# A change to a kernel

A Trainium2 kernel in raw Bass. Each change is traced through the code before it is run; then its result is given, and at the end why.

## The inputs

From the reference program:

~~~python
D_MODEL = 1024
BATCH = 1
SEQ = 1024
DEPTH = 1
SB_HEADS = 16
SB_HEAD_DIM = 64
SB_WIDTH = SB_HEADS * SB_HEAD_DIM
SB_BLOCK = 128
GLA_HEADS = 4
GLA_KEY_WIDTH = D_MODEL // 2
GLA_VALUE_WIDTH = D_MODEL
GLA_DK = GLA_KEY_WIDTH // GLA_HEADS
GLA_DV = GLA_VALUE_WIDTH // GLA_HEADS
GLA_GATE_RANK = 16
GLA_GATE_TAU = 16.0
GLA_CHUNK = 64
D_FF = -(-8 * D_MODEL // (3 * 256)) * 256
RMS_EPS = 1e-6
IN_SIZES = (SB_WIDTH, SB_WIDTH, SB_WIDTH,
            GLA_KEY_WIDTH, GLA_KEY_WIDTH, GLA_VALUE_WIDTH, GLA_VALUE_WIDTH, GLA_GATE_RANK,
            D_MODEL, D_MODEL)
IN_WIDTH = sum(IN_SIZES)
kernel_name = "hybrid_stickbreak_gla_gated_block"
_drawn_inputs = setup_inputs
def setup_inputs(seed: int = 0) -> dict:
    key = jax.random.key(seed)
    ks = jax.random.split(key, 16)
    f32 = jnp.float32
    nrm = lambda k, shape, fan_in: jax.random.normal(k, shape, f32) * (fan_in ** -0.5)
    gain = lambda k, shape: 1.0 + 0.02 * jax.random.normal(k, shape, f32)
    return {
        "x": jax.random.normal(ks[0], (BATCH, SEQ, D_MODEL), f32),
        "norm1_g": gain(ks[1], (DEPTH, D_MODEL)),
        "w_in": nrm(ks[2], (DEPTH, D_MODEL, IN_WIDTH), D_MODEL),
        "sb_q_norm_g": gain(ks[3], (DEPTH, SB_HEAD_DIM)),
        "sb_k_norm_g": gain(ks[4], (DEPTH, SB_HEAD_DIM)),
        "gla_gate_w2": nrm(ks[5], (DEPTH, GLA_GATE_RANK, GLA_KEY_WIDTH), GLA_GATE_RANK),
        "gla_gate_b": 0.1 * jax.random.normal(ks[6], (DEPTH, GLA_KEY_WIDTH), f32),
        "gla_out_norm_g": gain(ks[7], (DEPTH, GLA_DV)),
        "w_branch_sb": nrm(ks[8], (DEPTH, SB_WIDTH, D_MODEL), SB_WIDTH),
        "w_branch_gla": nrm(ks[9], (DEPTH, GLA_VALUE_WIDTH, D_MODEL), GLA_VALUE_WIDTH),
        "w_out": nrm(ks[10], (DEPTH, D_MODEL, D_MODEL), D_MODEL),
        "norm2_g": gain(ks[11], (DEPTH, D_MODEL)),
        "w_ffn_gate": nrm(ks[12], (DEPTH, D_MODEL, D_FF), D_MODEL),
        "w_ffn_up": nrm(ks[13], (DEPTH, D_MODEL, D_FF), D_MODEL),
        "w_ffn_down": nrm(ks[14], (DEPTH, D_FF, D_MODEL), D_FF),
    }
def setup_inputs(seed=0):
    import zlib
    import numpy as np
    out = dict(_drawn_inputs(seed))
    spreads = {}
    factors = {'norm1_g': 3.243,
     'sb_q_norm_g': 22.578,
     'sb_k_norm_g': 29.11,
     'gla_gate_b': 3.792,
     'gla_out_norm_g': 8.0,
     'norm2_g': 11.349}
    for name, (base, spread) in spreads.items():
        noise = np.random.default_rng([zlib.crc32(name.encode()), seed]).standard_normal(out[name].shape)
        drawn = base * np.exp(spread * noise) if base else spread * noise
        out[name] = __import__('jax').numpy.asarray(drawn.astype(out[name].dtype))
    for name, factor in factors.items():
        out[name] = (out[name] * factor).astype(out[name].dtype)
    return out
~~~

## The kernel

This version passes the check below. Parts that the changes do not touch are left out, as marked.

~~~python
from contextlib import ExitStack
import numpy as np
import concourse.bass as bass
from concourse import mybir
F32 = mybir.dt.float32
F32R = mybir.dt.float32r
I32 = mybir.dt.int32
BF16 = mybir.dt.bfloat16
ALU = mybir.AluOpType
ACT = mybir.ActivationFunctionType
AX_X = mybir.AxisListType.X
ds = bass.ds
P = 128
S = 1024
D = 1024
KT = D // P
TT = S // P
HALF = 512
NH = S // HALF
EPS = 1e-6
SB_HEADS, SB_DH = 16, 64
# ... lines 22 to 26 left out
TAU = 16.0
# ... lines 28 to 31 left out
def need(eng, sem, value):
    if isinstance(value, int) and value <= 0:
        return
    eng.wait_ge(sem, value)
class Chain:
    def __init__(self, eng, sem):
        self.eng, self.sem, self.base, self.n = eng, sem, 0, 0
# ... lines 39 to 48 left out
class Weights:
    def __init__(self, nc, ctx, name, ring):
        self.nc, self.ring, self.base = nc, ring, 0
        sb = lambda n, dt: ctx.enter_context(nc.sbuf_tensor(f"{name}_{n}", [P, ring, D], dt))
        sem = lambda n: ctx.enter_context(nc.semaphore(f"{name}_{n}"))
        self.ones = ctx.enter_context(nc.sbuf_tensor(f"{name}_ones", [P, 64], F32))
# ... lines 55 to 58 left out
    def prime_pool(self, pool):
        self.nc.gpsimd.memset(self.ones[:], 1.0).then_inc(self.rounded, 1)
        pool.wait_ge(self.rounded, 1)
        pool.sem_inc(self.ready, self.ring)
# ... lines 63 to 72 left out
    def split(self, pool, lot, step, done=None):
# ... lines 74 to 79 left out
        self.nc.gpsimd.tensor_scalar(hi[:, 64:D], raw[:, 64:D], 1.0, 0.0, ALU.mult, ALU.add).then_inc(self.rounded, 1)
        pool.wait_ge(self.rounded, self.base + lot + step + 2)
        for at in (slice(0, D // 2), slice(D // 2, D)):
# ... lines 83 to 90 left out
def project_part(nc, acc, wt, xt, half, part, parts):
    (w_hi, w_lo), (x_hi, x_lo) = wt, xt
    steps = [(a, b, k) for a, b in ((w_hi, x_hi), (w_hi, x_lo), (w_lo, x_hi)) for k in range(KT)]
    per = len(steps) // parts
    ins = None
    for n in range(part * per, (part + 1) * per):
        a, b, k = steps[n]
        ins = nc.tensor.matmul(acc, a[:, k, :], b[:, k, half * HALF:(half + 1) * HALF],
                               start=(n == 0), stop=(n == len(steps) - 1))
    return ins
def constants(nc, ctx):
    sb = lambda n, shape, dt: ctx.enter_context(nc.sbuf_tensor(n, shape, dt))
    c = {
        "ident": sb("ident", [P, P], F32), "ident_b": sb("ident_b", [P, P], BF16),
# ... lines 105 to 128 left out
    for _ in range(3):
        rsqrt_newton(nc, chain, ms, y, u)
def norm_transposed(nc, c, name, src, x, g_all, ssq, gain, hT, W, following):
# ... lines 132 to 135 left out
    with ExitStack() as ctx:
        sb = lambda n, shape, dt=F32: ctx.enter_context(nc.sbuf_tensor(f"{name}_{n}", shape, dt))
        sem = lambda n: ctx.enter_context(nc.semaphore(f"{name}_{n}"))
# ... lines 139 to 141 left out
        bank = [ctx.enter_context(nc.psum_tensor(f"{name}_t{i}", [P, 4, P], F32)) for i in range(BANKS)]
# ... lines 143 to 147 left out
        t_done = sem("t_done")
# ... lines 149 to 153 left out
        with nc.Block() as block:
            @block.sync
            def _(sp):
# ... lines 157 to 163 left out
            def _(act):
# ... lines 165 to 170 left out
                def high(i):
                    for half in range(2):
                        act.wait_ge(t_done, 2 * i + half + 1)
                        nc.scalar.copy(block_of(h_hi, i, half), bank[(2 * i + half) % BANKS][:]).then_inc(hi_done, 1)
# ... lines 175 to 184 left out
            def _(pool):
# ... lines 186 to 190 left out
            def _(dve):
                chain = Chain(dve, dve_step)
                dve.sem_inc(lo_done, BANKS)
# ... lines 194 to 199 left out
                def scale(i):
# ... lines 201 to 204 left out
                def low(i):
                    for half in range(2):
                        dve.wait_ge(hi_done, 2 * i + half + 1)
                        nc.vector.tensor_tensor(block_of(h_lo, i, half), bank[(2 * i + half) % BANKS][:],
                                                block_of(h_hi, i, half), ALU.subtract).then_inc(lo_done, 1)
# ... lines 210 to 218 left out
            def _(pe):
                pe.wait_ge(const_made, CONSTANTS)
                for i in range(TT):
                    pe.wait_ge(xg_ready, i + 1)
                    for half in range(2):
# ... lines 224 to 227 left out
                            ins = nc.tensor.transpose(bank[u][:, q, :], xg[:, i, k * P:(k + 1) * P], c["ident"][:])
                        ins.then_inc(t_done, 1)
SLOTS = 32
SCORE_SLOT = [0, 1, 2, 3, 4, 5, 6, 7, 9, 11, 12, 13, 14, 15, 16, 17]
SCORE_STEPS = [(hh, tb) for hh in range(2) for tb in range(TT)]
WEIGHT_STEPS = [(hh, g, j) for hh in range(2) for g in range(NH) for j in range(4 * g + 4)]
WEIGHT_SLOT = list(range(6, 10)) + list(range(11, 31))
NSC, NWT = len(SCORE_STEPS), len(WEIGHT_STEPS)
# ... lines 236 to 247 left out
BRANCH_SLOT = 22
BRANCH_TILES = 6
BRANCH_RING = 3
# ... lines 251 to 257 stand in the diff
        ps = lambda n, shape: ctx.enter_context(nc.psum_tensor(f"sb_{n}", shape, F32))
        sem = lambda n: ctx.enter_context(nc.semaphore(f"sb_{n}"))
        qs = [sb(f"qs{e}", [P, S], F32R) for e in range(2)]
        kh = [sb(f"kh{e}", [P, S], F32R) for e in range(2)]
        kl = [sb(f"kl{e}", [P, S], F32R) for e in range(2)]
        k_new = sb("k_new", [P, S], F32)
        q_st = sb("q_st", [P, 2, S], F32R)
        k_st = sb("k_st", [P, 2, S], F32R)
        sq = sb("sq", [P, NH, HALF], F32)
        gains = sb("gains", [P, 2], F32)
        ms = sb("ms", [P, 2, TT * 2], F32)
# ... lines 269 to 279 stand in the diff
        o_low = sb("o_low", [SB_DH, HALF], F32)
        og = sb("og", [P, BRANCH_RING, S], F32)
        G = [ps(f"g{h}", [P, HALF]) for h in range(NH)]
        Z = [z0, ps("z1", [P, S])]
        T = ps("t", [P, HALF])
        O = ps("o", [P, HALF])
        g_loaded, gains_made = sem("g_loaded"), sem("gains_made")
        g_done = [sem(f"g_done{h}") for h in range(NH)]
        g_free = [sem(f"g_free{h}") for h in range(NH)]
        sq_ready = sem("sq_ready")
        k_rs_ready = sem("k_rs_ready")
        q_scale_ready = sem("q_scale_ready")
        q_high, k_high = sem("q_high"), sem("k_high")
        split_done = sem("split_done")
# ... lines 294 to 302 stand in the diff
        vt_done = sem("vt_done")
        v_high = sem("v_high")
        v_ready = sem("v_ready")
        av_done = sem("av_done")
        o_free = sem("o_free")
# ... lines 308 to 312 left out
        g_uses = lambda it: 7 + 7 * it
        t_uses = lambda it: NWT * it
        def rows_used(it, e, tb):
            before = WEIGHT_STEPS.index((0, tb // 4, tb)) + 1
            return t_uses(it) + before + (NWT if e == 1 else NWT // 2)
# ... lines 318 to 325 left out
        with nc.Block() as block:
            @block.sync
            def _(sp):
# ... lines 329 to 346 left out
                def send_gate(half, use, row):
                    sp.wait_ge(g_free[half], use + 2)
# ... lines 349 to 352 left out
                def send_o(it):
                    sp.wait_ge(o_free, 4 * it + 5)
                    sp.dma_start(osb_t[ds(it * P, P), :], ot[:]).then_inc(ot_out, 16)
# ... lines 356 to 382 left out
                sp.wait_ge(z_done, NSC * PAIRS)
# ... lines 384 to 391 left out
            @block.gpsimd
            def _(pool):
                W.split(pool, 0, 1)
# ... lines 395 to 409 stand in the diff
                    else:
                        splits = {0: (5, 0), 10: (6, 1), 19: (7, 3), 25: (8, 6)}
                    for s in range(SLOTS):
# ... lines 413 to 420 stand in the diff
                pe.sem_inc(av_done, 2)
                pe.sem_inc(t_done, NWT)
                def fill(it_units, step, eighth, use):
# ... lines 424 to 426 left out
                    if part == 0:
                        pe.wait_ge(g_free[half], use + 1)
# ... lines 429 to 431 left out
                def mean_squares(prep, x, half, use):
                    pe.wait_ge(sq_ready, 4 * prep + 2 * x + half + 1)
                    pe.wait_ge(g_free[half], use + 1)
# ... lines 435 to 438 left out
                def spread_k_rs(prep, half, use):
                    pe.wait_ge(k_rs_ready, prep + 1)
                    pe.wait_ge(g_free[half], use + 1)
                    for t in range(TT // 2):
                        ins = nc.tensor.transpose(G[half][:, t * P:(t + 1) * P], k_rs[:, half * (TT // 2) + t, :],
                                                  c["ident"][:])
                    ins.then_inc(g_done[half], 1)
# ... lines 446 to 452 stand in the diff
                        fill(0, step, eighth, (0, 2, 5)[step])
                    if step < 2:
                        for half in range(NH):
# ... lines 456 to 461 left out
                for eighth in range(8):
                    fill(0, 3, eighth, 6)
                def scores(it, n):
# ... lines 465 to 471 stand in the diff
                    q = qs[e][:, tb * P:(tb + 1) * P]
                    for a in range(0, width, HALF):
                        b = min(a + HALF, (width + 255) // 256 * 256)
                        nc.tensor.matmul(z[:, a:b], q, kh[e][:, a:b], start=True, stop=False)
                        nc.tensor.matmul(z[:, a:b], q, kl[e][:, a:b], start=False, stop=(b < width))
                    nc.tensor.matmul(z[:, width - P:width], c["ident_b"][:], c["not_before"][:],
                                     start=False, stop=True).then_inc(z_done, 1)
                def transposes(it, m, last):
                    e, g, j = WEIGHT_STEPS[m]
# ... lines 481 to 487 stand in the diff
                    for tb in range(first, 4 * g + 4):
                        ins = nc.tensor.transpose(bank[:, (tb - 4 * g) * P:(tb - 4 * g + 1) * P],
                                                  rows[g][:, tb - 4 * g, j * P:(j + 1) * P], c["ident"][:])
                    ins.then_inc(t_done, 1)
                def weigh(it, m):
                    e, g, j = WEIGHT_STEPS[m]
                    a = max(j - 4 * g, 0) * P
                    if j == 0:
                        pe.wait_ge(o_free, 4 * it + 2 * e + g + 1)
                    pe.wait_ge(lo_ready, t_uses(it) + m + 2)
# ... lines 498 to 504 left out
                        both()
                        nc.tensor.matmul(o, v[:, j, e, 0], lo, start=False, stop=False).then_inc(av_done, 1)
# ... lines 507 to 513 stand in the diff
                        at = slice(half * HALF, (half + 1) * HALF)
                        for n, (wp, xp) in enumerate(((0, 0), (0, 1), (1, 0))):
                            nc.tensor.matmul(Z[0][:, at], w[wp][:, k, :], hT[xp][:, k, at],
                                             start=(k == 0 and n == 0), stop=False)
                def body(it, last):
                    for s in range(SLOTS):
# ... lines 520 to 526 stand in the diff
                        if not last and s in MS_SLOT and s not in MS_AFTER:
                            squares(MS_SLOT.index(s))
                        if not last and s in SPREAD_SLOT and s not in SPREAD_AFTER:
                            spread(SPREAD_SLOT.index(s))
                        at = LAST_FILL.index(s) if last and s in LAST_FILL else s
# ... lines 532 to 538 stand in the diff
                        if not last and s in SPREAD_AFTER:
                            spread(SPREAD_SLOT.index(s))
                        if done is not None:
                            weigh(it, done)
                        if last and 0 <= s - BRANCH_SLOT < BRANCH_TILES:
# ... lines 544 to 556 stand in the diff
                    nc.scalar.activation(sq[:, half, :], G[half][:], ACT.Square, scale=SB_DH ** -0.5).then_inc(sq_ready, 1)
                def high_q(prep, half):
                    need(act, stacked, 16 * STACKS * prep)
                    nc.scalar.copy(q_st[:, 0, half * HALF:(half + 1) * HALF], G[half][:]).then_inc(q_high, 1)
                def high_k(prep, half, use):
                    act.wait_ge(g_free[half], use + 2)
# ... lines 563 to 571 stand in the diff
                        act.wait_ge(av_done, used)
                    nc.scalar.copy(v[:, 4 * part:4 * part + 4, :, 0, :], v_block(part)).then_inc(v_high, 1)
                def gate(n_done, half, use):
                    act.wait_ge(g_done[half], use + 1)
                    act.wait_ge(gs_out, 16 * (NH * n_done + 1))
                    nc.scalar.activation(sq[:, half, :], G[half][:], ACT.Sigmoid).then_inc(g_free[half], 1)
                for half in range(NH):
                    square(half, 0)
                for half in range(NH):
                    square(half, 2)
                    high_q(0, half)
# ... lines 583 to 589 stand in the diff
                    gate(0, half, 6)
                def sigmoids(it, n):
                    e, tb = SCORE_STEPS[n]
# ... lines 593 to 604 stand in the diff
                    act.wait_ge(t_done, t_uses(it) + m + 1 + NWT)
                    act.wait_ge(av_done, NWT * it + m + 1)
                    nc.scalar.copy(wt_hi[:, m % 2, a:HALF], weight_bank(m, last)[:, a:HALF]).then_inc(hi_ready, 1)
                def copy_o(it, e, g):
                    m = WEIGHT_STEPS.index((e, g, 4 * g + 3))
                    act.wait_ge(av_done, 2 + NWT * it + m + 1)
                    nc.scalar.copy(o_low[:], O[SB_DH:P, :]).then_inc(half_copied, 1)
                def branch_high(i):
                    act.wait_ge(og_in[i % BRANCH_RING], 16 * (i // BRANCH_RING + 1))
                    nc.scalar.copy(hT[0][:, i, :], og[:, i % BRANCH_RING, :]).then_inc(og_high, 1)
                def body(it, last):
                    for s in range(SLOTS):
# ... lines 617 to 621 left out
                        if not last:
                            if s in (4, 8):
                                if s == 4:
                                    act.wait_ge(gs_out, 16 * (NH * (it + 1) + 1))
                                square(s // 4 - 1, g_uses(it))
                            if s in (12, 16):
                                square(s // 4 - 3, g_uses(it) + 2)
                                high_q(it + 1, s // 4 - 3)
# ... lines 630 to 636 stand in the diff
                                gate(it + 1, 0, g_uses(it) + 6)
                        elif s - 1 in LAST_FILL[3::4]:
                            i = LAST_FILL[3::4].index(s - 1)
                            gate(PAIRS + i // 2, i % 2, g_uses(it) + i // 2)
# ... lines 641 to 644 left out
                    if not last:
                        high_v(it + 1, 1, NWT * (it + 1) + 2)
                        gate(it + 1, 1, g_uses(it) + 6)
                rounds(act, PAIRS, body)
# ... lines 649 to 658 stand in the diff
                def copy_k(prep, half, use):
                    dve.wait_ge(sq_ready, 4 * prep + half + 1)
                    nc.vector.tensor_copy(k_new[:, half * HALF:(half + 1) * HALF], G[half][:]
                                          ).then_inc(g_free[half], 1)
                def low_q(prep, half):
                    dve.wait_ge(q_high, NH * prep + half + 1)
                    at = slice(half * HALF, (half + 1) * HALF)
                    nc.vector.tensor_tensor(q_st[:, 1, at], G[half][:], q_st[:, 0, at], ALU.subtract
                                            ).then_inc(g_free[half], 1)
                def copy_ms(x, half, use):
                    dve.wait_ge(g_done[half], use + 1)
                    nc.vector.tensor_reduce(ms[:, x, TT * half:TT * (half + 1)],
                                            G[half][:].rearrange("p (h d) -> p h d", d=SB_DH), AX_X, ALU.add
                                            ).then_inc(g_free[half], 1)
                def k_root(prep, use, part):
                    if part == 0:
                        chain.enter(SB_CHAIN * prep)
                        for half in range(NH):
                            dve.wait_ge(g_free[half], use + 2)
                        chain.link(nc.vector.tensor_scalar(ms[:, 0, :], ms[:, 0, :], EPS, None, ALU.add))
                        rsqrt_guess(nc, chain, ms[:, 0, :], rms[:, 0, :])
                    rsqrt_newton(nc, chain, ms[:, 0, :], rms[:, 0, :], tmp[:])
                def repeat_k_rs():
                    nc.vector.tensor_copy(k_rs[:].rearrange("p t (e d) -> p (t e) d", e=2),
                                          rms[:, 0, :, None].to_broadcast([P, TT * 2, SB_DH])).then_inc(k_rs_ready, 1)
                def q_root(use):
                    for half in range(NH):
# ... lines 686 to 695 stand in the diff
                    at = slice(half * HALF, (half + 1) * HALF)
                    nc.vector.scalar_tensor_tensor(k_new[:, at], k_new[:, at], gains[:, 0:1], G[half][:],
                                                   ALU.mult, ALU.mult).then_inc(g_free[half], 1)
                def low_k(prep, half):
                    dve.wait_ge(k_high, NH * prep + half + 1)
                    at = slice(half * HALF, (half + 1) * HALF)
                    nc.vector.tensor_tensor(k_st[:, 1, at], k_new[:, at], k_st[:, 0, at], ALU.subtract
                                            ).then_inc(split_done, 1)
                def sum_o(it, e, g):
                    dve.wait_ge(half_copied, 4 * it + 2 * e + g + 1)
# ... lines 706 to 713 stand in the diff
                    nc.vector.tensor_tensor(at[1], v_block(part), at[0], ALU.subtract).then_inc(v_ready, 1)
                for half in range(NH):
                    copy_k(0, half, 0)
# ... lines 717 to 724 left out
                    copy_ms(1, half, 3)
                for half in range(NH):
                    scale_k(half, 4)
# ... lines 728 to 741 stand in the diff
                    dve.wait_ge(hi_ready, t_uses(it) + m + 1)
                    nc.vector.tensor_tensor(wt_lo[:, m % 2, a:HALF], weight_bank(m, last)[:, a:HALF], wt_hi[:, m % 2, a:HALF],
                                            ALU.subtract).then_inc(lo_ready, 1)
                def branch_low(i):
                    dve.wait_ge(og_high, i + 1)
                    nc.vector.tensor_tensor(hT[1][:, i, :], og[:, i % BRANCH_RING, :], hT[0][:, i, :], ALU.subtract
                                            ).then_inc(og_low, 1)
                def body(it, last):
                    for s in range(SLOTS):
# ... lines 751 to 755 left out
                        if not last:
# ... lines 757 to 760 left out
                            if s in (11, 12, 13):
                                k_root(it + 1, g_uses(it) + 1, s - 11)
                            if s == 13:
                                repeat_k_rs()
                            if s in MS_SLOT:
                                i = MS_SLOT.index(s)
                                copy_ms(i // 2, i % 2, g_uses(it) + 2 * (i // 2) + 1)
                            if s in SCALE_SLOT:
# ... lines 769 to 774 stand in the diff
                                q_root(g_uses(it) + 3)
                        if done is not None and WEIGHT_STEPS[done][2] == 4 * WEIGHT_STEPS[done][1] + 3:
                            sum_o(it, *WEIGHT_STEPS[done][:2])
# ... lines 778 to 783 stand in the diff
CHUNKS = S // P
LEVELS = 8
GLA_UNITS = 6
GLA_TILES = GLA_UNITS * (GLA_HEADS + 1)
# ... lines 788 to 795 left out
def linear_attention(nc, c, hT, w_in, w2, gate_b, out_gain, ogla_t, gates_t, W, following, tail, tail_out):
    with ExitStack() as ctx:
        sb = lambda n, shape, dt=F32: ctx.enter_context(nc.sbuf_tensor(f"gla_{n}", shape, dt))
        ps = lambda n, shape: ctx.enter_context(nc.psum_tensor(f"gla_{n}", shape, F32))
        sem = lambda n: ctx.enter_context(nc.semaphore(f"gla_{n}"))
# ... lines 801 to 817 left out
        vt = sb("vt", [P, 2, S])
# ... lines 819 to 827 left out
        G = [ps(f"g{h}", [P, HALF]) for h in range(NH)]
        SC = ps("s", [P, LEVELS, P])
        O = [ps(f"o{b}", [P, HALF]) for b in range(2)]
# ... lines 831 to 839 left out
        g_free = [sem(f"g_free{h}") for h in range(NH)]
# ... lines 841 to 849 left out
        t_done, t_free = sem("t_done"), sem("t_free")
        o_done, o_free = sem("o_done"), sem("o_free")
# ... lines 852 to 857 left out
        g_uses = lambda it: 7 + (GLA_UNITS + 1) * it
# ... lines 859 to 865 left out
        with nc.Block() as block:
            @block.sync
            def _(sp):
# ... lines 869 to 898 left out
            def _(pool):
# ... lines 900 to 929 left out
            def _(pe):
                def fill(lot, step, eighth, use):
# ... lines 932 to 934 left out
                    if part == 0:
                        pe.wait_ge(g_free[half], use + 1)
# ... lines 937 to 939 left out
                def transpose_v(n, use):
# ... lines 941 to 944 left out
                        ins = nc.tensor.transpose(T[:, q * P:(q + 1) * P], vt[:, d, j * P:(j + 1) * P], c["ident"][:])
                    ins.then_inc(t_done, 1)
# ... lines 947 to 954 left out
                def next_logits(prep, half, use):
                    pe.wait_ge(w2_ready, prep + 1)
                    pe.wait_ge(g_free[half], use + 1)
                    at = slice(half * HALF, (half + 1) * HALF)
                    nc.tensor.matmul(G[half][:], w2_h[:], lr_st[:, at], start=True, stop=True).then_inc(g_done[half], 1)
                def low_rank():
                    pe.wait_ge(cleared, 3)
                    pe.wait_ge(lr_split, 2)
                    for half in range(NH):
                        pe.wait_ge(g_free[half], 2)
                        steps = [(part, k) for part in hT for k in range(KT)]
# ... lines 966 to 980 left out
                def scores(it, ch):
# ... lines 982 to 985 left out
                    nc.tensor.transpose(T[:, 0:P], k_out[:, at], c["ident"][:]).then_inc(t_done, 1)
# ... lines 987 to 991 left out
                def outputs(it, ch):
                    at, o = slice(ch * P, (ch + 1) * P), O[ch % 2][:, 0:GLA_DV]
                    pe.wait_ge(o_free, CHUNKS * it + ch + 1)
# ... lines 995 to 1004 left out
                def transpose_o(it, n):
# ... lines 1006 to 1012 left out
                    ins.then_inc(t_done, 1)
                def body(it, last):
                    for s in range(GLA_SLOTS):
# ... lines 1016 to 1021 left out
                        if not last:
                            if s in LOGIT_SLOT:
                                next_logits(it + 1, LOGIT_SLOT.index(s), g_uses(it) + 1)
                            if s in V_SLOT_GLA:
                                n = V_SLOT_GLA.index(s)
                                if n == 0:
                                    for half in range(NH):
                                        pe.wait_ge(g_free[half], use_of(it, 3) + 2)
# ... lines 1030 to 1034 left out
            def _(act):
                for sem_ in (o_free, o_free, ssq_ready):
                    act.sem_inc(sem_, 1)
                def copy_vt(d, half, use):
                    act.wait_ge(g_done[half], use + 1)
                    nc.scalar.copy(vt[:, d, half * HALF:(half + 1) * HALF], G[half][:]).then_inc(g_free[half], 1)
                def copy_r(d, half, use):
                    act.wait_ge(g_done[half], use + 1)
                    nc.scalar.copy(RT[:, d, half * HALF:(half + 1) * HALF], G[half][:]).then_inc(g_free[half], 1)
                def sigmoid_r(d):
                    nc.scalar.activation(vt[:, d, :], RT[:, d, :], ACT.Sigmoid).then_inc(r_sig, 1)
                def copy_v(n, use):
                    d, cg = n // 2, n % 2
                    act.wait_ge(t_done, use + 1)
                    nc.scalar.copy(V[:, 4 * cg:4 * cg + 4, d * P:(d + 1) * P],
                                   T[:].rearrange("p (j n) -> p j n", j=4)).then_inc(t_free, 1)
                def log_sigmoid(prep, use):
# ... lines 1052 to 1055 left out
                    nc.scalar.activation(e, e, ACT.Exp, scale=-1.0).then_inc(abs_ready, 1)
# ... lines 1057 to 1062 left out
                def next_exp(prep):
                    act.wait_ge(abs_ready, abs_uses(prep) + 2)
                    nc.scalar.activation(decay[:, 0, :], decay[:, 0, :], ACT.Exp, scale=-1.0).then_inc(abs_ready, 1)
# ... lines 1066 to 1068 left out
                def exponential(prep, task):
# ... lines 1070 to 1074 left out
                    nc.scalar.activation(e, C[:] if task == 0 else e, ACT.Exp,
                                         scale=1.0 / TAU).then_inc(e_ready, 1)
# ... lines 1077 to 1081 left out
                for half in range(NH):
                    at = slice(half * HALF, (half + 1) * HALF)
                    act.wait_ge(g_free[half], 3)
                    nc.scalar.copy(lr_st[0:LR, at], lr_t[:, at]).then_inc(lr_high, 1)
                    nc.scalar.copy(lr_st[64:64 + LR, at], lr_t[:, at]).then_inc(lr_stacked, 1)
# ... lines 1087 to 1100 left out
                def copy_kt(it, ch):
                    act.wait_ge(t_done, t_uses(it) + ch + 1)
                    nc.scalar.copy(kt[:, ch % 2, :], T[:, 0:P]).then_inc(t_free, 1)
                def copy_o(it, ch):
                    act.wait_ge(o_done, CHUNKS * it + ch + 1)
                    nc.scalar.copy(obuf[:, ch, :], O[ch % 2][:, 0:GLA_DV]).then_inc(o_free, 1)
                    act.wait_ge(o_free, CHUNKS * it + ch + 3)
# ... lines 1108 to 1110 left out
                def send_gate(n, half, use):
# ... lines 1112 to 1117 left out
                    nc.scalar.activation(dst[:, at], G[half][:], ACT.Sigmoid).then_inc(g_free[half], 1)
                    act.wait_ge(g_free[half], use + 2)
                    act.dma_start(gates_t[(10 + n) * P:(11 + n) * P, at], dst[:, at]).then_inc(out, 16)
                def body(it, last):
                    for s in range(GLA_SLOTS):
# ... lines 1123 to 1126 left out
                        if s in (1, 4):
                            if s == 1:
                                for half in range(NH):
                                    act.wait_ge(g_free[half], g_uses(it) + 1)
# ... lines 1131 to 1162 left out
            def _(dve):
                chain = Chain(dve, dve_step)
                for sem_ in (g_free[0], g_free[1], s_free, st_free):
                    dve.sem_inc(sem_, 1)
# ... lines 1167 to 1173 left out
                nc.vector.tensor_tensor(w2_st[64:P, :], w2_raw[64:P, :], w2_st[64:P, :], ALU.subtract).then_inc(w2_split, 1)
                dve.wait_ge(w2_split, 2)
                def stack_low_rank(half):
                    at = slice(half * HALF, (half + 1) * HALF)
                    dve.wait_ge(lr_half, half + 1)
                    nc.vector.tensor_tensor(lr_t[:, at], G[half][0:LR, :], lr_part[:, at], ALU.add).then_inc(g_free[half], 1)
                    dve.wait_ge(g_free[half], 3)
# ... lines 1181 to 1184 left out
                def copy_q(half, use):
                    dve.wait_ge(g_done[half], use + 1)
                    nc.vector.tensor_scalar(q_new[:, half * HALF:(half + 1) * HALF], G[half][:], GLA_DK ** -0.5,
                                            None, ALU.mult).then_inc(g_free[half], 1)
                def copy_k(half, use):
                    dve.wait_ge(g_done[half], use + 1)
                    nc.vector.tensor_copy(k_new[:, half * HALF:(half + 1) * HALF], G[half][:]
                                          ).then_inc(g_free[half], 1)
# ... lines 1193 to 1195 left out
                def cumulate(prep, use):
# ... lines 1197 to 1201 left out
                    nc.vector.tensor_scalar(e1, flat, gb_h[:], 0.0, ALU.add, ALU.min).then_inc(s_free, 1)
# ... lines 1203 to 1358 left out
    at = t % (TT // 2)
# ... lines 1360 to 1364 left out
def merge_and_project(nc, o_t, osb_out, gates_t, weights, w_out, x, y, y_in, gla_parts, gla_acc, W, merged, ssq, next_gain, gain_in,
# ... lines 1366 to 1371 left out
    with ExitStack() as ctx:
        sb = lambda n, shape, dt=F32: ctx.enter_context(nc.sbuf_tensor(f"mp_{n}", shape, dt))
        sem = lambda n: ctx.enter_context(nc.semaphore(f"mp_{n}"))
# ... lines 1375 to 1378 left out
        ps = lambda n: ctx.enter_context(nc.psum_tensor(f"mp_{n}", [P, HALF], F32))
# ... lines 1380 to 1397 left out
        def steps(eng, prologue, step):
# ... lines 1399 to 1403 left out
        with nc.Block() as block:
            @block.sync
            def _(sp):
# ... lines 1407 to 1438 left out
            def _(pool):
                def step(i, u, last):
# ... lines 1441 to 1443 left out
                    if last:
                        W.split(pool, 6 * i, 5 + 3 * u, (pe_done, base(j) + 2 * NH))
                        pool.wait_ge(gain_in, 16)
                        for t in range(POOL_WEIGHTED):
                            pool.wait_ge(out_free, tile_done(t))
                            rows, gain, dst = by_quarter(y[:, t, :]), by_quarter(gain_all[:]), xg_tile(xg, t)
# ... lines 1450 to 1454 left out
            def _(act):
# ... lines 1456 to 1471 left out
                def scale(t):
# ... lines 1473 to 1488 left out
            def _(dve):
# ... lines 1490 to 1526 left out
                def add(bank, o, done):
# ... lines 1528 to 1557 left out
            def _(pe):
# ... lines 1559 to 1580 left out
                def out_products(bank, o, b, n, start, stop):
                    hi, lo = W.hi[:, n % 2, :], W.lo[:, n % 2, :]
                    rows, cols = slice(o // NH * P, (o // NH + 1) * P), slice((o % NH) * HALF, (o % NH + 1) * HALF)
# ... lines 1584 to 1619 left out
def norm_and_feed_forward(nc, c, ssq, y, g_all, xg, work, raw_g, raw_in, w_gate, w_up, w_down, out):
# ... lines 1621 to 1632 left out
    G, U = 0, 1
    with ExitStack() as ctx:
        sb = lambda n, shape, dt=F32, stack=ctx: stack.enter_context(nc.sbuf_tensor(f"ff_{n}", shape, dt))
        sem = lambda n: ctx.enter_context(nc.semaphore(f"ff_{n}"))
# ... lines 1637 to 1659 left out
        ps = lambda n: ctx.enter_context(nc.psum_tensor(f"ff_{n}", [P, HALF], F32))
# ... lines 1661 to 1696 left out
        with nc.Block() as block:
            @block.sync
            def _(sp):
# ... lines 1700 to 1722 left out
            def _(pool):
# ... lines 1724 to 1793 left out
            def _(act):
                def scale(tile):
# ... lines 1796 to 1894 left out
            def _(dve):
# ... lines 1896 to 1976 left out
                def add(n, ch):
# ... lines 1978 to 2007 left out
            def _(pe):
                def flip(bank, tile, x):
                    for q in range(KH):
                        ins = nc.tensor.transpose(tr[bank][:, q, :], xg_tile(xg, tile)[:, x, q, :], c["ident"][:])
# ... lines 2012 to 2057 left out
                def down_block(ch):
                    for n, (nh, t) in enumerate(D_GROUPS):
# ... lines 2060 to 2066 left out
                        rows = slice(t % 4 * P, (t % 4 + 1) * P)
# ... lines 2068 to 2083 left out
def layer(nc, x, norm1_g, w_in, sb_q_norm_g, sb_k_norm_g, gla_gate_w2, gla_gate_b, gla_out_norm_g,
# ... lines 2085 to 2088 left out
    with ExitStack() as ctx:
        sb = lambda stack, n, shape, dt=F32: stack.enter_context(nc.sbuf_tensor(n, shape, dt))
# ... lines 2091 to 2098 left out
        with ExitStack() as branches:
            W = Weights(nc, branches, "w", 2)
            g_all = sb(branches, "g_all", [P, D])
            ot = g_all
            ot_out = branches.enter_context(nc.semaphore("sb_ot_out"))
            ot_read = branches.enter_context(nc.semaphore("gla_ot_read"))
            with ExitStack() as heads:
# ... lines 2106 to 2116 left out
                z0 = heads.enter_context(nc.psum_tensor("z0", [P, S], F32))
# ... lines 2118 to 2143 left out
~~~

## The check

Each version is built for the chip and then run in the instruction-level simulator with its race detector on. The run must end, and the outputs must be finite and agree with the reference within bounds. A version can fail by a data race, a semaphore race, a deadlock, NaN or inf, wrong values, a read of memory that it has not written, or a refusal by the build. The simulator fills memory that was never written with NaN and refuses most reads of bytes that still belong to an earlier tile.

## Change 1, to the kernel above

~~~diff
--- before.py
+++ after.py
@@ -251,7 +251,7 @@
 SPREAD_AFTER = [14, 18]
 SCALE_SLOT = [14, 19]
 HIGH_K_SLOT = [15, 20]
-SCORE_AFTER = 1
+SCORE_AFTER = (1, 5, 6, 7, 9, 14, 15, 16, 17)
 def stick_breaking(nc, c, hT, w_in, qk_gains, osb_t, gates_t, W, following, ot, ot_out, ot_read, ogla_t, z0, y, y_in):
     with ExitStack() as ctx:
         sb = lambda n, shape, dt: ctx.enter_context(nc.sbuf_tensor(f"sb_{n}", shape, dt))
@@ -269,11 +269,11 @@
         rms = sb("rms", [P, 2, TT * 2], F32)
         tmp = sb("tmp", [P, TT * 2], F32)
         k_rs = sb("k_rs", [P, TT, P], F32)
-        q_scale = sb("q_scale", [P, 2, TT * 2], F32)
-        vt = sb("vt", [P, S], F32)
+        q_scale = sb("q_scale", [P, TT * 2], F32)
+        vt = sb("vt", [P, S + 1], F32)
+        steps = k_rs[:].rearrange("p t c -> p (t c)")
+        ends = sb("ends", [SB_DH, 2, TT], F32)
         v = sb("v", [P, TT, 2, 2, SB_DH], F32R)
-        rest = sb("rest", [P, 2, S + 1], F32)
-        beta = sb("beta", [P, 2, S], F32)
         rows = [sb(f"rows{g}", [P, 4, HALF * (g + 1)], F32) for g in range(NH)]
         wt_hi = sb("wt_hi", [P, 2, HALF], F32R)
         wt_lo = sb("wt_lo", [P, 2, HALF], F32R)
@@ -294,9 +294,10 @@
         half_copied = sem("half_copied")
         stacked = sem("stacked")
         z_done = sem("z_done")
-        z_free = sem("z_free")
-        row_ready = sem("row_ready")
+        rest_ready = sem("rest_ready")
         scanned = sem("scanned")
+        vt_copied = sem("vt_copied")
+        ends_ready = sem("ends_ready")
         t_done = sem("t_done")
         hi_ready = sem("hi_ready")
         lo_ready = sem("lo_ready")
@@ -395,15 +396,6 @@
                 W.split(pool, 0, 2, (g_done[1], 1))
                 W.split(pool, 0, 3, (g_done[1], 3))
                 W.split(pool, 0, 4, (g_done[1], 6))
-                for _ in range(2):
-                    pool.sem_inc(row_ready, 1)
-                def weights(it, n):
-                    e, tb = SCORE_STEPS[n]
-                    width = (tb + 1) * P
-                    pool.wait_ge(scanned, NSC * it + n + 1)
-                    pool.wait_ge(t_done, rows_used(it, e, tb))
-                    nc.gpsimd.tensor_tensor(rows[tb // 4][:, tb % 4, 0:width], beta[:, n % 2, 0:width],
-                                            rest[:, n % 2, 1:width + 1], ALU.mult).then_inc(row_ready, 1)
                 def body(it, last):
                     if last:
                         splits = {0: (5, 0), LAST_FILL[7] + 2: (6, 1), LAST_FILL[15] + 2: (7, 2)}
@@ -413,8 +405,6 @@
                         if s in splits:
                             step, uses = splits[s]
                             W.split(pool, units(it), step, (g_done[1], g_uses(it) + uses))
-                        if s - 1 in SCORE_SLOT:
-                            weights(it, SCORE_SLOT.index(s - 1))
                 rounds(pool, PAIRS, body)
             @block.tensor
             def _(pe):
@@ -446,7 +436,7 @@
                 def transpose_v(part, copied):
                     pe.wait_ge(g_free[part], copied)
                     for j in range(4 * part, 4 * part + 4):
-                        ins = nc.tensor.transpose(Z[1][:, j * P:(j + 1) * P], vt[:, j * P:(j + 1) * P], c["ident"][:])
+                        ins = nc.tensor.transpose(Z[1][:, j * P:(j + 1) * P], steps[:, j * P:(j + 1) * P], c["ident"][:])
                     ins.then_inc(vt_done, 1)
                 for step in range(3):
                     for eighth in range(8):
@@ -465,7 +455,7 @@
                     e, tb = SCORE_STEPS[n]
                     if n == 0:
                         pe.wait_ge(stacked, 16 * STACKS * (it + 1))
-                    pe.wait_ge(z_free, NSC * it + n + 1)
+                    pe.wait_ge(scanned, NSC * it + n + 1)
                     if n == 1:
                         pe.wait_ge(v_ready, 2 * (it + 1))
                     z, width = Z[n % 2], (tb + 1) * P
@@ -481,7 +471,7 @@
                     bank = weight_bank(m, last)
                     first = max(j, 4 * g)
                     if j == 0:
-                        pe.wait_ge(row_ready, 2 + NSC * it + 8 * e + 4 * g + 4)
+                        pe.wait_ge(scanned, 2 + NSC * it + 8 * e + 4 * g + 4)
                     if last and m == TAIL_STEP:
                         pe.wait_ge(g_free[0], g_uses(it) + LAST_GATES + 1)
                     pe.wait_ge(lo_ready, t_uses(it) + m + (0 if last and m >= TAIL_STEP else 1))
@@ -507,7 +497,7 @@
                 def branch_tile(it, k):
                     if k == 0:
                         W.take(pe, units(it), 6)
-                        pe.wait_ge(z_free, 2 + NSC * it + NSC - 1)
+                        pe.wait_ge(scanned, 2 + NSC * it + NSC - 1)
                     pe.wait_ge(og_low, k + 1)
                     w = W.tile(6)
                     for half in range(NH):
@@ -520,7 +510,7 @@
                         m, done = step_in(s), step_in(s - 1)
                         if m is not None:
                             transposes(it, m, last)
-                        if s in SCORE_SLOT and s != SCORE_AFTER:
+                        if s in SCORE_SLOT and s not in SCORE_AFTER:
                             scores(it, SCORE_SLOT.index(s))
                         squares = lambda i: mean_squares(it + 1, i // 2, i % 2, g_uses(it) + 2 * (i // 2) + 1)
                         spread = lambda i: spread_k_rs(it + 1, i, g_uses(it) + 4)
@@ -532,7 +522,7 @@
                         u, eighth = slot_of_unit(at)
                         if s in LAST_FILL if last else u < 4:
                             fill(units(it), FIRST_UNITS + u, eighth, g_uses(it) + (u if last else (0, 2, 5, 6)[u]))
-                        if s == SCORE_AFTER:
+                        if s in SCORE_AFTER:
                             scores(it, SCORE_SLOT.index(s))
                         if not last and s in MS_AFTER:
                             squares(MS_SLOT.index(s))
@@ -544,13 +534,11 @@
                             branch_tile(it, s - BRANCH_SLOT)
                         if not last and s in V_SLOT:
                             if s == V_SLOT[0]:
-                                pe.wait_ge(z_free, NSC * (it + 1) + 2)
+                                pe.wait_ge(scanned, NSC * (it + 1) + 2)
                             transpose_v(V_SLOT.index(s), g_uses(it) + 7)
                 rounds(pe, PAIRS, body)
             @block.scalar
             def _(act):
-                for sem_ in (z_free, z_free):
-                    act.sem_inc(sem_, 1)
                 act.sem_inc(gs_out, 16)
                 def square(half, use):
                     act.wait_ge(g_done[half], use + 1)
@@ -563,9 +551,10 @@
                     need(act, stacked, 16 * STACKS * prep)
                     at = slice(half * HALF, (half + 1) * HALF)
                     nc.scalar.copy(k_st[:, 0, at], k_new[:, at]).then_inc(k_high, 1)
-                def copy_vt(half, use):
+                def copy_vt(prep, half, use):
                     act.wait_ge(g_done[half], use + 1)
-                    nc.scalar.copy(vt[:, half * HALF:(half + 1) * HALF], G[half][:]).then_inc(g_free[half], 1)
+                    need(act, ends_ready, 2 * prep)
+                    nc.scalar.copy(vt[:, 1 + half * HALF:1 + (half + 1) * HALF], G[half][:]).then_inc(vt_copied, 1)
                 def high_v(prep, part, used=None):
                     act.wait_ge(vt_done, 2 * prep + part + 1)
                     if used is not None:
@@ -583,7 +572,7 @@
                 for half in range(NH):
                     high_k(0, half, 4)
                 for half in range(NH):
-                    copy_vt(half, 5)
+                    copy_vt(0, half, 5)
                 for part in range(2):
                     high_v(0, part)
                 for half in range(NH):
@@ -593,12 +582,9 @@
                     if n == 0:
                         act.wait_ge(q_scale_ready, it + 1)
                     act.wait_ge(z_done, NSC * it + n + 1)
-                    act.wait_ge(row_ready, NSC * it + n + 1)
                     width = (tb + 1) * P
-                    scale = [q_scale[:, x, 2 * tb + e:2 * tb + e + 1] for x in range(2)]
-                    nc.scalar.activation(rest[:, n % 2, 0:width], Z[n % 2][:, 0:width], ACT.Sigmoid, scale=scale[0])
-                    nc.scalar.activation(beta[:, n % 2, 0:width], Z[n % 2][:, 0:width], ACT.Sigmoid,
-                                         scale=scale[1]).then_inc(z_free, 1)
+                    nc.scalar.activation(Z[n % 2][:, 0:width], Z[n % 2][:, 0:width], ACT.Sigmoid,
+                                         scale=q_scale[:, 2 * tb + e:2 * tb + e + 1]).then_inc(rest_ready, 1)
                 def wt_high(it, m, last):
                     e, g, j = WEIGHT_STEPS[m]
                     a = max(j - 4 * g, 0) * P
@@ -630,7 +616,7 @@
                             if s in HIGH_K_SLOT:
                                 high_k(it + 1, HIGH_K_SLOT.index(s), g_uses(it) + 4)
                             if s in (20, 24):
-                                copy_vt((s - 20) // 4, g_uses(it) + 5)
+                                copy_vt(it + 1, (s - 20) // 4, g_uses(it) + 5)
                             if s == V_SLOT[1] + 1:
                                 high_v(it + 1, 0, NWT * it + (NWT - 4) + 2)
                             if s == 28:
@@ -649,10 +635,10 @@
             @block.vector
             def _(dve):
                 chain = Chain(dve, dve_step)
-                for sem_ in (g_free[0], g_free[1], lo_ready, o_free):
+                for sem_ in (g_free[0], g_free[1], lo_ready, o_free, scanned, scanned):
                     dve.sem_inc(sem_, 1)
                 dve.sem_inc(ot_out, 16)
-                nc.vector.memset(rest[:], 1.0)
+                nc.vector.memset(vt[:, 0:1], 0.0).then_inc(vt_copied, 1)
                 dve.wait_ge(g_loaded, 64)
                 nc.vector.tensor_tensor(gains[:, 0:1], gains[:, 0:1], gains[:, 1:2], ALU.mult).then_inc(gains_made, 1)
                 dve.wait_ge(gains_made, 1)
@@ -686,10 +672,8 @@
                         dve.wait_ge(g_free[half], use + 2)
                     chain.link(nc.vector.tensor_scalar(ms[:, 1, :], ms[:, 1, :], EPS, None, ALU.add))
                     rsqrt(nc, chain, ms[:, 1, :], rms[:, 1, :], tmp[:])
-                    for x in range(2):
-                        ins = nc.vector.tensor_scalar(q_scale[:, x, :], rms[:, 1, :], (-1, 1)[x] * SB_DH ** -0.5,
-                                                      None, ALU.mult)
-                    ins.then_inc(q_scale_ready, 1)
+                    nc.vector.tensor_scalar(q_scale[:], rms[:, 1, :], -(SB_DH ** -0.5), None, ALU.mult
+                                            ).then_inc(q_scale_ready, 1)
                     assert chain.n == SB_CHAIN
                 def scale_k(half, use):
                     dve.wait_ge(g_done[half], use + 1)
@@ -706,8 +690,21 @@
                     if e == 0 and g == 0:
                         dve.wait_ge(ot_read, 16 * NH)
                         dve.wait_ge(ot_out, 16 * (it + 1))
-                    nc.vector.tensor_tensor(ot[e * SB_DH:(e + 1) * SB_DH, g * HALF:(g + 1) * HALF],
-                                            O[0:SB_DH, :], o_low[:], ALU.add).then_inc(o_free, 1)
+                    dve.wait_ge(ends_ready, 2 * (it + 1))
+                    for tb in range(4 * g, 4 * g + 4):
+                        at = slice((tb - 4 * g) * P, (tb - 4 * g + 1) * P)
+                        ins = nc.vector.scalar_tensor_tensor(ot[e * SB_DH:(e + 1) * SB_DH, tb * P:(tb + 1) * P],
+                                                             O[0:SB_DH, at], ends[:, e, tb:tb + 1], o_low[:, at],
+                                                             ALU.add, ALU.add)
+                    ins.then_inc(o_free, 1)
+                def differ(prep, half, use):
+                    dve.wait_ge(vt_copied, 1 + 2 * prep + half + 1)
+                    at = slice(half * HALF, (half + 1) * HALF)
+                    nc.vector.tensor_tensor(steps[:, at], vt[:, at], G[half][:], ALU.subtract
+                                            ).then_inc(g_free[half], 1)
+                def take_ends(prep):
+                    for e in range(2):
+                        nc.vector.tensor_copy(ends[:, e, :], vt[e * SB_DH:(e + 1) * SB_DH, P::P]).then_inc(ends_ready, 1)
                 def low_v(prep, part):
                     dve.wait_ge(v_high, 2 * prep + part + 1)
                     at = [v[:, 4 * part:4 * part + 4, :, x, :] for x in range(2)]
@@ -728,14 +725,19 @@
                 for half in range(NH):
                     low_k(0, half)
                 q_root(3)
+                for half in range(NH):
+                    differ(0, half, 5)
+                take_ends(0)
                 for part in range(2):
                     low_v(0, part)
                 def row(it, n):
                     e, tb = SCORE_STEPS[n]
-                    width, b = (tb + 1) * P, n % 2
-                    dve.wait_ge(z_free, 2 + NSC * it + n + 1)
-                    back = rest[:, b, width - 1::-1] if width == S + 1 else rest[:, b, 0:width][:, ::-1]
-                    nc.vector.tensor_tensor_scan(back, back, back, 1.0, ALU.mult, ALU.bypass).then_inc(scanned, 1)
+                    width = (tb + 1) * P
+                    dve.wait_ge(rest_ready, NSC * it + n + 1)
+                    dve.wait_ge(t_done, rows_used(it, e, tb))
+                    nc.vector.tensor_tensor_scan(rows[tb // 4][:, tb % 4, 0:width][:, ::-1], Z[n % 2][:, 0:width][:, ::-1],
+                                                 W.ones[:, 0:1].to_broadcast([P, width]), 1.0, ALU.mult, ALU.bypass
+                                                 ).then_inc(scanned, 1)
                 def wt_low(it, m, last):
                     e, g, j = WEIGHT_STEPS[m]
                     a = max(j - 4 * g, 0) * P
@@ -769,6 +771,8 @@
                                 scale_k(SCALE_SLOT.index(s), g_uses(it) + 4)
                             if s in HIGH_K_SLOT:
                                 low_k(it + 1, HIGH_K_SLOT.index(s))
+                            if s in (20, 24):
+                                differ(it + 1, (s - 20) // 4, g_uses(it) + 5)
                             if s == V_SLOT[1] + 1:
                                 low_v(it + 1, 0)
                             if s == 29:
@@ -778,6 +782,7 @@
                         if last and 0 <= s - SPLIT_SLOT < KT:
                             branch_low(s - SPLIT_SLOT)
                     if not last:
+                        take_ends(it + 1)
                         low_v(it + 1, 1)
                 rounds(dve, PAIRS, body)
 GLA_SLOTS = 48
~~~

### Trace

1. Hunks in order.
- `SCORE_AFTER` becomes a tuple of nine slots.
- `q_scale` shrinks to [P,16], `vt` grows to [P,1025], `steps` aliases `k_rs`, `ends` [64,2,8] is new, `rest` and `beta` go.
- `z_free` and `row_ready` go; `rest_ready`, `vt_copied`, `ends_ready` come.
- Pool loses `weights` and its two primes.
- PE: `transpose_v` reads `steps`; four waits move to `scanned`; `scores` is issued later in nine slots.
- ACT: `copy_vt` writes `vt` at offset 1 and increments `vt_copied`; one sigmoid in place in `Z`.
- DVE: primes `scanned` twice, zeroes `vt[:, 0:1]`, one `q_scale` op, new `sum_o`, `differ`, `take_ends`; the scan goes from `Z` to `rows`.

2. Does the algebra hold? Let R[j] be the product of rest[i] for i from j to width-1. The old weight is beta[j]·R[j+1] = R[j+1] − R[j], with R[width] = 1. Summation by parts gives the sum of R[j]·(v[j-1] − v[j]) plus v[width-1], with v[-1] = 0. `differ` forms `vt[:, at] - G[half]`, where `vt[:, c]` holds v[c-1]. `vt[..., P::P]` over 1025 columns gives 128 to 1024, eight values, v[127] to v[1023], which is v[width-1] for tb = 0 to 7. Skipped blocks j > tb lie beyond width. The identity is exact.

3. Is a semaphore miscounted? The `scanned` primes equal the old `z_free` primes. `scores` n needs `scanned` ≥ 16·it+n+1, so n=2 needs 3, the scan of n=0, which is the last reader of `Z[0]`. `transposes` at e=0, g=0 needs 6, scans 0 to 3; at e=1, g=1 it needs 18, all sixteen. `branch_tile` needs 17+16·it, scan 14, the last on `Z[0]`. `transpose_v` needs 16(it+1)+2, scan 15 on `Z[1]`. All four match.

4. `g_free` at use 5: the increment moves from `copy_vt` to `differ`, still one per half. `vt_copied` is 1 after the memset, then 2 and 3 for prep 0; `differ(0,0)` waits 2, `differ(0,1)` waits 3, `differ(1,0)` waits 4. Two engines increment it. Could value 1 or 2 come from different increments? No wait uses 1. Value 2 could be the two ACT copies without the memset only if they were unordered, but `copy_vt(0, 0)` follows `g_done` use 5, which needs `g_free` increments by DVE ops issued after the memset on a FIFO queue. ACT and DVE reads of `G[half]` are separated by `vt_copied`.

5. `differ(·,1)` reads `vt[:, 512:1024]`; column 512 comes from copy half 0, covered by the count. `copy_vt` half 1 writes columns 513 to 1024 while `differ` half 0 reads 0 to 511, so they are disjoint. `take_ends` has no wait of its own, but it follows the wait in `differ(prep, 1)` on the same queue, which covers both ACT copies. The next overwrite of `vt` waits `ends_ready` ≥ 2·prep, and `take_ends` is issued after both `differ` reads.

6. The alias `steps` = `k_rs`. `differ` overwrites what `spread_k_rs` transposes read. `spread` increments `g_done` at use 4, and `scale_k` waits for it on DVE before `differ`: slots 14 and 19 precede 20 and 24. `transpose_v` waits `g_free[part]` ≥ g_uses+7, the `differ` increment. The reverse direction: `repeat_k_rs` at slot 13 overwrites `steps` read by the earlier `transpose_v`. DVE ran `low_v(·,1)` before, which waits `v_high`, which waits `vt_done`. DVE write after DVE write (`differ` then `repeat_k_rs`, and the converse) is ordered through the same chains, via `k_rs_ready` and `g_free`.

7. `ends`: `sum_o` waits `ends_ready` ≥ 2(it+1). `take_ends(it+1)` overwrites `ends` after `sum_o(it, 1, 1)` at slot 31 with no wait between them. This is a write after read on one engine. The Trainium skill, PSUM — Partial Sum Buffer, states that the VectorE queue is strict FIFO; the documented same-engine hazard concerns reads after writes. The read of `ends` is a scalar load of an earlier instruction, so program order covers it on the chip; a stricter detector remains a residual risk.

8. The scan overwrites `rows`. The wait `rows_used` moved from Pool to DVE. With `t_done` primed to 24, e=0 needs 24·it+before+12, which is transposes index 12+before−1 of the previous trip; e=1, tb=0 needs 24·it+25, step 0 of this trip. Is there a cycle? For e=1, tb=3 (n=11, slot 13) step 3 ran at slot 9. For tb=4 (n=12, slot 14), (0,1,4) is index 8, slot 11+4 = 15. For tb=7 (n=15, slot 17), index 11, slot 18. Those transposes come one slot after the score on PE. Transposes m=8 wait `lo_ready` ≥ 9, which with one prime is `wt_low` of step 7 (slot 14). If DVE issued `row(12)` ahead of `wt_low(7)`, it would block. The DVE and ACT slot order at lines 751 to 755 and 617 to 621 is left out. On PE, `scores(14)` at slot 16 needs scan 12, which needs the slot 15 transposes, already issued. `scores(15)` at slot 17 needs scan 13, step 9, slot 16. `transposes(12)` at slot 19 needs scan 11 only. The printed waits form no cycle.

9. Operand legality. The sigmoid writes fp32 in place to PSUM, a 4-byte dtype. The scan takes one PSUM input, `Z`, and one SBUF input, `W.ones` broadcast, written by `prime_pool` long before and unused under bypass. `differ` has one PSUM input. In `sum_o`, `O[0:64]` is PSUM; the SBUF inputs `ends` and `o_low` both start at partition 0, so the rule in the Trainium skill, VectorE: DVE Perf Modes, on equal SBUF start partitions holds. `take_ends` for e=1 copies partitions 64 to 127 into 0 to 63, the shift ACT already makes for `o_low`, with a single input.

10. PSUM state. ACT's write to `Z` leaves the written-bits alone, and every score block opens with `start=True`. Bank access by PE, ACT and DVE is chained through `z_done`, `rest_ready` and `scanned`. Masked columns need rest = 1, given by the negative scale as before. SBUF use falls by about 16 KiB.

11. Is precision lost? With gains near 22.6·29.1 the sigmoids saturate, so R is mostly 0 or 1. The telescoping sum runs over the masked part of the diagonal block, up to 128 terms, with hi and lo splits of both `v` and the weights, leaving errors near fp32 rounding. `steps` is fp32 for the transpose, as `vt` was.

12. No fault follows from the printed lines. The riskiest new access is `differ` writing `k_rs` under the name `steps`, closed by `dve.wait_ge(g_done[half], use + 1)` in `scale_k` and by the `g_free` wait in `transpose_v`. Remaining possibilities, in order: a flagged same-engine overwrite of `ends`, a block from the unseen DVE slot order. The forecast is a pass.

Verdict before the run: it passes the check (chance of passing: 66 in 100).

### Result

The version failed with a data race.

~~~text
RaceCondition: Single-core race (core 0)
WRITE(sb_ends) without proper synchronization with prior op READ(sb_ends) which is DVE instruction #689, but this WRITE is only synchronized with DVE instructions through #688.
Prior Instruction I-5909 : DVE TensorScalarPtr wait:S[sb_ends_ready]>=R[DVE_tmp_5631] out=[dt.float32@g_all_set+66048:[[1024, 64], [1, 128]]] in=[dt.float32@sb_o_set:[[512, 64], [1, 128]], dt.float32@sb_ends_set+12:[[16, 64], [1, 1]], dt.float32@sb_o_low_set:[[512, 64], [1, 128]]] op0=AluOpType.add reverse0=False op1=AluOpType.add reverse1=False apply_transpose=False is_tensor_scalar_addr=False is_scalar_tensor_tensor=True is_tensor_tensor_scan=False negate_second_output=False 
Current Instruction I-5914 : DVE TensorCopy out=[dt.float32@sb_ends_set+8:[[16, 64], [1, 8]]] in=[dt.float32@sb_vt_set+65728:[[1025, 64], [128, 8]]]  update:S[sb_ends_ready]++1
~~~

## Trying a fix

Step 7 found this overwrite but accepted it: I-5909 (DVE #689) is the `tb = 4` read in `sum_o(it, 1, 1)`, I-5914 the `e = 1` copy of `take_ends(it + 1)`, synchronized through #688. The repair must wait for `o_free` at `4 * it + 5`, which covers all four reads.

~~~diff
--- before.py
+++ after.py
@@ -783,4 +783,5 @@
                             branch_low(s - SPLIT_SLOT)
                     if not last:
+                        dve.wait_ge(o_free, 4 * it + 5)
                         take_ends(it + 1)
                         low_v(it + 1, 1)
~~~

One prime and four `sum_o` increments per trip bring `o_free` to `4 * it + 5` exactly when the last read of `ends` is complete, the count `send_o` uses. That `sum_o` precedes the wait on the same queue, so the wait cannot block itself. `take_ends(0)` has no earlier reader. The remaining risk is a later-trip fault that the first message hid, such as an ordering in unseen lines or a value error. Chance of passing: 85 in 100.

The patched version passed the check.

The run confirms that a wait on `o_free` at `4 * it + 5` orders the overwrite of `ends`, and that no second fault lay behind the race in the check; the patched version was not run on a chip. The patch cures the fault and keeps the whole change. That `sum_o(it, 1, 1)` runs before the new wait rests partly on left-out lines, where `done` is set on DVE; the message bears it out with I-5909 ahead of I-5914.

## Why change 1 failed

The rule comes from the message: here the overwrite needs a wait or an explicit drain that covers the earlier read, even on the same engine. Before the change there was no `ends` to protect. Harm on a chip is not shown. By the model of held instructions in the Trainium skill, VectorE: DVE Perf Modes, the `e = 0` copy of `take_ends` starts only when every earlier Vector instruction has finished, because its output starts at partition 0 and the output of `sum_o(it, 1, 1)` before it starts at partition 64. If that model holds, the patch adds no order that the chip lacked; no vendor document describes the model, and the semaphore wait does not depend on it.

The trace in hindsight. Step 7 named the exact pair, then closed it with "program order covers it on the chip; a stricter detector remains a residual risk". It treated FIFO issue as completion order and closed on the absence of a documented write-after-read hazard. The forecast concerned the detector, and no line ordered the pair: the last wait before `take_ends` belongs to `sum_o` itself, ahead of its reads. The code shows the habit of waiting on the engine's own semaphore, as in `dve.wait_ge(gains_made, 1)`.

Step 12's "No fault follows from the printed lines" is false, since the read, the overwrite and the lines between them are all printed. It listed this race first among the remaining possibilities, yet named `steps` the riskiest access, although `steps` had a closing line and the overwrite of `ends` had none. Step 4 also leans on FIFO order, for `vt_copied`; those lines stand unchanged in the patched version. The counts in steps 3 and 8 recount correctly. Step 1 says that `scores` is issued later in nine slots; slot 1 was already `SCORE_AFTER`, so it moves in eight.

To carry over. When an engine in a raw Bass kernel overwrites bytes that it read earlier, find before the overwrite a semaphore wait that covers the last read, directly or through another engine, or an explicit drain. If only program order stands between a compute instruction that reads them and a later one that only overwrites them, as here, forecast a data race in this check.
